# A change to a kernel

A Trainium2 kernel in raw Bass. Each change is traced through the code before it is run; then its result is given, and at the end why.

## The inputs

From the reference program:

~~~python
D_MODEL = 1024
BATCH = 1
SEQ = 1024
DEPTH = 2
HEAD_DIM = 64
GRID_W = 64
RMS_EPS = 1e-6
NEG = -1e30
A_HEADS = 8
B_HEADS = 8
DILATED_BRANCHES = ((128, 1), (512, 4), (2048, 16))
WIN_BLOCK = 128
NA_ROWS = 8
NA_COLS = 16
C_HEADS = 16
Q_LORA = 384
KV_LORA = 128
QK_NOPE = 64
QK_ROPE = 32
V_DIM = 64
ROPE_THETA = 10000.0
Q_BLOCK = 128
T5_BUCKETS = 32
T5_MAX_DIST = 1024
T5_HEADS = max(A_HEADS, C_HEADS)
D_FF = -(-8 * D_MODEL // (3 * 256)) * 256
N_EVEN = (DEPTH + 1) // 2
N_ODD = DEPTH // 2
kernel_name = "hybrid_dilated_natten_mla_encoder"
_drawn_inputs = setup_inputs
def setup_inputs(seed: int = 0) -> dict:
    key = jax.random.key(seed)
    ks = jax.random.split(key, 20)
    f32 = jnp.float32
    def w(k, shape, fan_in):
        return jax.random.normal(k, shape, f32) * (fan_in ** -0.5)
    def gain(k, shape):
        return 1.0 + 0.01 * jax.random.normal(k, shape, f32)
    mix_a_b = (A_HEADS + B_HEADS) * HEAD_DIM
    return {
        "x": jax.random.normal(ks[0], (BATCH, SEQ, D_MODEL), f32),
        "t5_table": 0.1 * jax.random.normal(ks[1], (T5_BUCKETS, T5_HEADS), f32),
        "attn_norm": gain(ks[2], (DEPTH, D_MODEL)),
        "ffn_norm": gain(ks[3], (DEPTH, D_MODEL)),
        "even_w_in": w(ks[4], (N_EVEN, D_MODEL, 3 * mix_a_b), D_MODEL),
        "na_rpb": 0.1 * jax.random.normal(ks[5], (N_EVEN, B_HEADS, 2 * NA_ROWS - 1, 2 * NA_COLS - 1), f32),
        "even_w_out": w(ks[6], (N_EVEN, mix_a_b, D_MODEL), mix_a_b),
        "odd_w_in": w(ks[7], (N_ODD, D_MODEL, Q_LORA + KV_LORA + QK_ROPE), D_MODEL),
        "mla_q_norm": gain(ks[8], (N_ODD, Q_LORA)),
        "mla_w_uq": w(ks[9], (N_ODD, Q_LORA, C_HEADS * (QK_NOPE + QK_ROPE)), Q_LORA),
        "mla_kv_norm": gain(ks[10], (N_ODD, KV_LORA)),
        "mla_w_uk": w(ks[11], (N_ODD, KV_LORA, C_HEADS * QK_NOPE), KV_LORA),
        "mla_w_uv": w(ks[12], (N_ODD, KV_LORA, C_HEADS * V_DIM), KV_LORA),
        "odd_w_out": w(ks[13], (N_ODD, C_HEADS * V_DIM, D_MODEL), C_HEADS * V_DIM),
        "ffn_w_gate": w(ks[14], (DEPTH, D_MODEL, D_FF), D_MODEL),
        "ffn_w_up": w(ks[15], (DEPTH, D_MODEL, D_FF), D_MODEL),
        "ffn_w_down": w(ks[16], (DEPTH, D_FF, D_MODEL), D_FF),
        "final_norm": gain(ks[17], (D_MODEL,)),
    }
def setup_inputs(seed=0):
    import zlib
    import numpy as np
    out = dict(_drawn_inputs(seed))
    spreads = {}
    factors = {'t5_table': 4.676,
     'attn_norm': 8.0,
     'ffn_norm': 5.646,
     'na_rpb': 4.706,
     'mla_q_norm': 8.0,
     'mla_kv_norm': 8.0,
     'final_norm': 5.748}
    for name, (base, spread) in spreads.items():
        noise = np.random.default_rng([zlib.crc32(name.encode()), seed]).standard_normal(out[name].shape)
        drawn = base * np.exp(spread * noise) if base else spread * noise
        out[name] = __import__('jax').numpy.asarray(drawn.astype(out[name].dtype))
    for name, factor in factors.items():
        out[name] = (out[name] * factor).astype(out[name].dtype)
    return out
~~~

## The kernel

This version passes the check below. Parts that the changes do not touch are left out, as marked.

~~~python
from contextlib import ExitStack
import concourse.bass as bass
from concourse import mybir
F32 = mybir.dt.float32
F32R = mybir.dt.float32r
ALU = mybir.AluOpType
ACT = mybir.ActivationFunctionType
P = 128
SEQ = 1024
DM = 1024
KT = DM // P
HALF = SEQ // 2
QB = SEQ // P
HD = 64
# ... lines 15 to 18 left out
QT, KVT, ROPE = 3, 1, 32
UQ = HD + ROPE
C_SCALE = float(UQ) ** -0.5
EPS = 1e-6
GRID = 64
NROW = 14
PADW = 128
BIG = 3.0e38
TW = SEQ + SEQ - P
REL = 2 * SEQ
NSTEP = 2 * QB
# ... lines 30 to 32 left out
TB_A = NSB * SEQ
TB_B = NSB * BW
OFF_B = TB_B + 2 * 2 * NROW * GRID
MASK_B = OFF_B + NROW * GRID
SIN = TB_A + 2 * TW
# ... lines 38 to 86 left out
def at(phase, sem, n, it=0, per=0):
    unit = 16 if sem in DMAS else 1
    v = (BASE[phase].get(sem, 0) + n) * unit
    return v if per == 0 else it * (per * unit) + v
def flipped(ap):
    return ap.rearrange("p (b c) -> p b c", c=P)[:, :, ::-1]
def blocks(ap):
    return ap.rearrange("p (b c) -> p b c", c=P)
def build(nc, x, t5, gains, w_even, rpb, w_even_out, w_odd, w_uq, w_uk, w_uv, w_odd_out, w_gate, w_up,
          w_down, eye, flip, onehot, cos, sin, mask_b, out):
    ctx = ExitStack()
    with ctx:
        def sb(name, shape, dt):
            return ctx.enter_context(nc.sbuf_tensor(name, shape, dt))
        xT = sb("xT", [P, KT * SEQ], F32)
        stage = sb("stage", [P, 2, KT * P], F32)
        row = sb("row", [P, SEQ], F32)
        rstd = sb("rstd", [P, SEQ], F32)
        hT = sb("hT", [P, 2, KT, SEQ], F32R)
        W = sb("W", [P, 3, 2, KT * P], F32R)
# ... lines 107 to 119 left out
        x3 = xT[:, :].rearrange("p (j t) -> p j t", j=KT)
# ... lines 121 to 123 left out
        def score(t, w):
            return xT[:, t % NSB * w:(t % NSB + 1) * w]
        psS = [ctx.enter_context(nc.psum_tensor(f"psS{b}", [P, SEQ], F32)) for b in range(2)]
        psD = [ctx.enter_context(nc.psum_tensor(f"psD{b}", [P, HALF], F32)) for b in range(4)]
# ... lines 128 to 131 left out
        offs = nc.dram_tensor("offs", (8 * 15, PADW), F32, kind="Internal").ap()
        names = sorted({k for _, d in PHASES for k in d}
                       | {"const", "setup", "passed", "xl0", "xl1", "xl2", "xl3", "scr", "toh"})
        S = {k: ctx.enter_context(nc.semaphore("s_" + k)) for k in names}
# ... lines 136 to 138 left out
        def whalf(w, s, k, c=P, n=P, off=0):
            return W[:, w, s, off + k * c:off + k * c + n]
        def latent_ops(e):
            q = [qk[:, 4 * e, :], qk[:, 4 * e + 1, :]]
            return q + ([qk[:, 2, :], qk[:, 3, :]] if e == 0 else [hT[:, 0, 4, :], hT[:, 1, 4, :]])
        block = ctx.enter_context(nc.Block())
        @block.sync
        def _(sp):
            sp.dma_start(xT[0:33, ONEHOT:ONEHOT + REL], onehot[:, :]).then_inc(S["toh"], 16)
# ... lines 148 to 153 left out
            sp.dma_start(xT[0:32, T5E:T5E + 16], t5[:, :]).then_inc(S["toh"], 16)
            sp.dma_start(xT[0:120, PADT + 48:PADT + 79], rpb[:, :]).then_inc(S["toh"], 16)
            sp.wait_ge(S["toh"], 48)
            sp.dma_start(offs[:, :], xT[0:120, PADT:PADT + PADW]).then_inc(S["scr"], 16)
            sp.wait_ge(S["tc"], at("load", "tc", 6))
            sp.dma_start(rel_a[:, :], xT[0:8, VREL:VREL + REL]).then_inc(S["scr"], 16)
            sp.dma_start(rel_c[:, :], xT[32:48, VREL:VREL + REL]).then_inc(S["scr"], 16)
# ... lines 161 to 164 left out
            def load(ph, n, src, it=0, per=0):
                sp.wait_ge(S["ws"], at(ph, "ws", n - 1, it, per))
                plain(sp)
                k, c = src.shape[1], src.shape[2]
                sp.dma_start(stage[:, n % 2, 0:k * c].rearrange("p (k c) -> p k c", k=k), src)\
                    .then_inc(S[f"st{n % 2}"], 16)
            def even_pair(ph, it, p, col):
                for c, first in enumerate((8 * HD, 0, 16 * HD)):
                    w = w_even[:, bass.ds(it * (2 * P) + (col + p * P + first), P)]
                    load(ph, 3 * p + c, w.rearrange("(k p) c -> p k c", p=P), it, 6)
            def rel_table(rel, e, head):
                plain(sp)
                src = bass.AP(tensor=rel.tensor, offset=head * REL, ap=[[1, P], [1, TW]])
                sp.dma_start(xT[:, TB_A + e * TW:TB_A + (e + 1) * TW], src).then_inc(S[f"tb{e}"], 16)
            sp.wait_ge(S["scr"], 48)
            sp.wait_ge(S["pk"], at("load", "pk", 1))
            sp.wait_ge(S["nl"], at("norm_a0", "nl", 16))
            with sp.Fori(0, 2, 1) as it:
                for p in range(2):
                    even_pair("attn_a", it, p, 0)
# ... lines 185 to 195 stand in the diff
                        for d in range(2):
                            src = bass.AP(tensor=offs.tensor,
                                          offset=it * (4 * 15 * PADW) + ((2 * p + e) * 15 + d) * PADW,
                                          ap=[[1, GRID], [PADW, NROW], [1, GRID]])
                            dst = xT[d * GRID:(d + 1) * GRID, OFF_B:OFF_B + NROW * GRID]
                            sp.dma_start(dst.rearrange("p (r c) -> p r c", c=GRID), src)\
                                .then_inc(S["of"], 16)
            def proj_weights(ph, w):
                sp.wait_ge(S["ws"], at(ph, "ws", 0))
                if ph == "proj_1":
                    sp.wait_ge(S["rp"], at(ph, "rp", 0))
                with sp.Fori(0, 4, 1) as it:
                    for n in range(2):
                        src = w[:, bass.ds(it * (2 * P) + n * P, P)]
                        load(ph, n, src.rearrange("(k p) c -> p k c", p=P), it, 2)
            def ffn_weights(ph, layer):
                with sp.Fori(0, NFF, 1) as it:
                    n = 0
                    for f in range(2):
                        for w in (w_gate, w_up):
                            src = w[layer, :, bass.ds(it * (2 * P) + f * P, P)]
                            load(ph, n, src.rearrange("(k p) c -> p k c", p=P), it, 6)
                            n += 1
                    for f in range(2):
                        src = w_down[layer, bass.ds(it * (2 * P) + f * P, P), :]
# ... lines 221 to 227 left out
            sp.wait_ge(S["pk"], at("norm_a1", "pk", 1))
            sp.wait_ge(S["nl"], at("norm_a1", "nl", 16))
            sp.wait_ge(S["ws"], at("attn_c", "ws", -1))
            sp.dma_start(cos_t, cos[:, :]).then_inc(S["cs"], 16)
            sp.dma_start(xT[:, SIN:SIN + SEQ], sin[:, :]).then_inc(S["cs"], 16)
            sp.wait_ge(S["kr_lo"], at("latent", "kr_lo", 2))
            uq = w_uq.rearrange("(k p) (h c) -> k p h c", p=P, c=UQ)
            with sp.Fori(0, NC_PAIRS, 1) as it:
                sp.wait_ge(S["ws"], at("attn_c", "ws", 0, it, 1))
                plain(sp)
                for k in range(QT):
                    sp.dma_start(stage[:, 0, k * P:(k + 1) * P].rearrange("p (h c) -> p h c", h=2),
                                 uq[k, :, bass.ds(it * 2, 2), 0:HD]).then_inc(S["st0"], 16)
                    o = QT * P + k * 2 * ROPE
                    sp.dma_start(stage[:, 0, o:o + 2 * ROPE].rearrange("p (h c) -> p h c", h=2),
                                 uq[k, :, bass.ds(it * 2, 2), HD:UQ]).then_inc(S["st0"], 16)
# ... lines 244 to 247 left out
                for e in range(2):
                    sp.wait_ge(S["red"], at("attn_c", "red", 8 * e - 8, it, 16))
# ... lines 250 to 258 left out
        def _(pool):
            for k, v in PRIME.items():
                pool.sem_inc(S[k], v * (16 if k in DMAS else 1))
            pool.memset(xT[0:33, T5E:T5E + 16], 1.0).then_inc(S["setup"], 1)
            pool.memset(xT[0:120, PADT:PADT + PADW], 0.0).then_inc(S["setup"], 1)
            pool.memset(ones[:, :], 1.0).then_inc(S["setup"], 1)
            pool.memset(eps[:, :], EPS).then_inc(S["setup"], 1)
            def split(ph, n, w, free, it=0, per=0, cols=KT * P, dmas=1, buf=None):
# ... lines 267 to 273 left out
                src, hi, lo = stage[:, b, 0:cols], W[:, w, 0, 0:cols], W[:, w, 1, 0:cols]
                plain(pool)
                pool.tensor_copy(hi, src).then_inc(S["whi"], 1)
                pool.wait_ge(S["whi"], at(ph, "whi", n + 1, it, per))
                pool.tensor_tensor(lo, src, hi.bitcast(F32), ALU.subtract).then_inc(S["ws"], 1)
# ... lines 279 to 286 left out
            def ffn_weights(ph):
                slots = [(0, ("sc", 0, 8)), (1, ("dn", 0, 16)), (2, ("dn", 0, 16)),
                         (0, ("sc", 2, 8)), (1, ("sc", 4, 8)), (2, ("sc", 6, 8))]
                with pool.Fori(0, NFF, 1) as it:
                    for n, (w, free) in enumerate(slots):
                        split(ph, n, w, free, it, 6)
            even_weights("attn_a")
            even_weights("attn_b")
            pool.wait_ge(S["sc"], at("proj_0", "sc", 19 - 3 - NSTEP))
# ... lines 296 to 298 left out
            pool.wait_ge(S["dn"], at("latent", "dn", 0))
            for n in range(5):
                split("latent", n, n % 3, ("sc", n - 2, 0) if n >= 3 else None,
                      cols=KT * P if n < 4 else KT * ROPE)
            pool.wait_ge(S["sc"], at("attn_c", "sc", 0))
            with pool.Fori(0, NC_PAIRS, 1) as it:
                split("attn_c", 0, 0, ("sc", 4 - 20, 20), it, 1, cols=QT * (P + 2 * ROPE) + 2 * P, dmas=8, buf=0)
            pool.wait_ge(S["sc"], at("proj_1", "sc", 4 - 20))
            proj_weights("proj_1")
            pool.wait_ge(S["sc"], at("ffn_1", "sc", 0))
# ... lines 309 to 317 stand in the diff
                return mm
            def h_of(s, k, h):
                return hT[:, s, k, h * HALF:(h + 1) * HALF]
            def mean_square(ph, tiles):
                u = 0
                for j0 in tiles:
                    for h in range(2):
                        for j in range(j0):
                            pe.wait_ge(S["sq"], at(ph, "sq", u + 1))
                            pe.matmul(psD[h][:, :], ones[:, :], row[:, (u % 2) * HALF:(u % 2 + 1) * HALF],
# ... lines 328 to 332 left out
            for c in range(4):
                mm = pe.matmul(psS[c // 2][0:8, (c % 2) * HALF:(c % 2 + 1) * HALF],
                               xT[0:33, T5E:T5E + 8], xT[0:33, ONEHOT + c * HALF:ONEHOT + (c + 1) * HALF],
                               start=True, stop=True)
            mm.then_inc(S["tv"], 1)
            for c in range(4):
                mm = pe.matmul(psD[c][0:16, :], xT[0:32, T5E:T5E + 16],
                               xT[0:32, ONEHOT + c * HALF:ONEHOT + (c + 1) * HALF], start=True, stop=True)
            mm.then_inc(S["tv"], 1)
            pe.wait_ge(S["const"], 48)
            pe.wait_ge(S["tc"], at("load", "tc", 2))
            for t in range(QB):
                pe.wait_ge(S[f"xl{t % 4}"], 16 * (t // 4 + 1))
                if t >= 2:
                    pe.wait_ge(S["xc"], at("load", "xc", t - 1))
                for j in range(KT):
                    mm = pe.transpose(psS[t % 2][:, j * P:(j + 1) * P], xin[t % 4][:, j * P:(j + 1) * P],
                                      eye_t[:, :])
                mm.then_inc(S["xt"], 1)
# ... lines 352 to 374 stand in the diff
                        pe.wait_ge(S["nm"], at(ph, "nm", u + 1, it, 16))
                        cut = (nt + 1) // 2
                        for b, (j0, j1) in enumerate(((0, cut), (cut, nt))):
                            pe.wait_ge(S["lo"], at(ph, "lo", 2 + 2 * u + b - 1, it, 34))
                            for j in range(j0, j1):
                                mm = pe.transpose(psD[b][:, (j - j0) * P:(j - j0 + 1) * P],
                                                  score(u, wide)[:, j * P:(j + 1) * P], flip_t[:, :])
                            mm.then_inc(S["tp"], 1)
                    if t >= 4 and t % 2 == 0 or t == NSTEP + 2:
                        g = (t - 4) // 2
                        if g < QB:
                            e = g // 4
                            k0, nk, _ = window((2 * g) % QB)
                            pe.wait_ge(S["lo"], at(ph, "lo", 2 + 4 * g + 4, it, 34))
                            pe.wait_ge(S["oa"], at(ph, "oa", g - 1, it, 8))
                            n = 0
                            for j in range(nk // P):
                                for s in range(2):
                                    mm = pe.matmul(psD[2 + g % 2][:, 0:256], vv[:, k0 // P + j, e, :],
                                                   PT[:, g % 2, s, j, :], start=n == 0,
                                                   stop=n == 2 * nk // P - 1)
                                    n += 1
                            mm.then_inc(S["pv"], 1)
            def turn_v(ph, it):
                pe.wait_ge(S["vt"], at(ph, "vt", 1, it, 1))
                for b in range(2):
                    pe.wait_ge(S["lo"], at(ph, "lo", b - 1, it, 34))
                    for j in range(4):
                        o = (4 * b + j) * P
                        mm = pe.transpose(psD[b][:, j * P:(j + 1) * P], row[:, o:o + P], eye_t[:, :])
                    mm.then_inc(S["tp"], 1)
            def even_operands(e, i):
                q = qk[:, 3 * e, i * P:(i + 1) * P]
                return [(q, qk[:, 3 * e + 1, :]), (q, qk[:, 3 * e + 2, :])]
            def even_phase(ph, norm, window, wide):
                with pe.Fori(0, 4, 1) as it:
                    for c, (ps, wait) in enumerate(((0, ("red", 0, 16)), (1, ("red", 0, 16)),
                                                    (0, ("kq_lo", 4, 6)))):
# ... lines 413 to 421 stand in the diff
                              {0: [("kq_lo", 6, 6)], 1: [("vt", 1, 1)]}, 1)
            even_phase("attn_a", "norm_a0", a_window, SEQ)
            even_phase("attn_b", None, b_window, BW)
            def proj(ph):
                pe.wait_ge(S["nl"], at(ph, "nl", 8))
                with pe.Fori(0, 4, 1) as it:
                    for n in range(2):
                        pe.wait_ge(S["ws"], at(ph, "ws", n + 1, it, 2))
                        pe.wait_ge(S["xa"], at(ph, "xa", n - 1, it, 2))
                        for h in range(2):
                            mm = product(psS[n], h, range(KT), lambda s, k, n=n: whalf(n, s, k), h_of)
                        mm.then_inc(S["sc"], 1)
            def ffn(ph, norm):
                with pe.Fori(0, NFF, 1) as it:
                    for f in range(2):
                        for g in range(2):
# ... lines 438 to 448 stand in the diff
                        pe.wait_ge(S["al"], at(ph, "al", 3 + h, it, 4))
                        for m in range(KT):
                            n = h * KT + m
                            pe.wait_ge(S["xa"], at(ph, "xa", n - 3, it, 16))
                            o = psD[n % 4][:, :]
                            for f in range(2):
                                c = h * HALF
                                pe.matmul(o, whalf(1 + f, 0, m), act[:, f, 0, c:c + HALF],
                                          start=f == 0, stop=False)
                                pe.matmul(o, whalf(1 + f, 0, m), act[:, f, 1, c:c + HALF],
                                          start=False, stop=False)
                                mm = pe.matmul(o, whalf(1 + f, 1, m), act[:, f, 0, c:c + HALF],
                                               start=False, stop=f == 1)
                            mm.then_inc(S["dn"], 1)
            proj("proj_0")
            pe.wait_ge(S["xa"], at("norm_f0", "xa", 0))
            mean_square("norm_f0", [KT])
            ffn("ffn_0", "norm_f0")
            pe.wait_ge(S["xa"], at("norm_a1", "xa", 0))
            mean_square("norm_a1", [KT])
            for c in range(5):
                pe.wait_ge(S["ws"], at("latent", "ws", c + 1))
# ... lines 471 to 480 stand in the diff
                qh, ql, kh, kl = latent_ops(e)
                b = slice(i * P, (i + 1) * P)
                return [(qh[0:UQ, b], kh[0:UQ, :]), (qh[0:UQ, b], kl[0:UQ, :]), (ql[0:UQ, b], kh[0:UQ, :])]
            pe.wait_ge(S["nl"], at("latent", "nl", 8))
            pe.wait_ge(S["kr_lo"], at("latent", "kr_lo", 2))
            o_r, o_k, o_v = QT * P, QT * (P + 2 * ROPE), QT * (P + 2 * ROPE) + P
            with pe.Fori(0, NC_PAIRS, 1) as it:
                ph = "attn_c"
# ... lines 489 to 498 stand in the diff
                        mm = product(psS[ps], h, ks, wop, h_of)
# ... lines 500 to 506 stand in the diff
            ffn("ffn_1", "norm_f1")
            pe.wait_ge(S["xa"], at("last", "xa", 0))
            mean_square("last", [KT])
            for t in range(QB):
                if t % 4 == 0:
                    pe.wait_ge(S["nt"], at("last", "nt", 8 * (t // 4 + 1)))
                if t >= 2:
                    pe.wait_ge(S["yc"], at("last", "yc", t - 1))
                for j in range(KT):
                    mm = pe.transpose(psS[t % 2][:, j * P:(j + 1) * P], x3[:, j, t * P:(t + 1) * P],
                                      eye_t[:, :])
                mm.then_inc(S["yt"], 1)
        @block.scalar
        def _(sc):
            def square(ph, u, src):
                sc.wait_ge(S["sqm"], at(ph, "sqm", u - 1))
                sc.activation(row[:, (u % 2) * HALF:(u % 2 + 1) * HALF], src, ACT.Square)\
                    .then_inc(S["sq"], 1)
            def root(ph, n, u, h, width):
                sc.wait_ge(S["sqm"], at(ph, "sqm", u))
                sc.activation(rstd[:, h * HALF:(h + 1) * HALF], psD[h][:, :], ACT.Sqrt,
                              bias=eps[:, 0:1], scale=1.0 / width).then_inc(S["sr"], 1)
            def keep_hi(ph, u, j, h):
                sc.wait_ge(S["nt"], at(ph, "nt", u + 1))
                sc.activation(hT[:, 0, j, h * HALF:(h + 1) * HALF], psD[2 + u % 2][:, :], ACT.Copy)\
                    .then_inc(S["nh"], 1)
            def norm(ph, keep=True):
# ... lines 534 to 546 left out
            sc.dma_start(park[:, :], xT[:, :]).then_inc(S["pk"], 16)
            norm("norm_a0")
            def attention(ph, it, window, wide, pair0):
                for t in range(NSTEP + 5):
                    if 2 <= t < NSTEP + 2:
# ... lines 552 to 555 left out
                        for b, (j0, j1) in enumerate(((0, cut), (cut, nt))):
# ... lines 557 to 559 left out
                            sc.activation(PT[:, g % 2, 0, j0:j1, q:q + P],
                                          blocks(psD[b][:, 0:(j1 - j0) * P]), ACT.Copy).then_inc(S["hi"], 1)
                    if t < NSTEP:
                        nk = window(t % QB)[1]
                        sc.wait_ge(S["red"], at(ph, "red", t + 1, it, 16))
# ... lines 565 to 578 left out
            def store_head(ph, it, g, pair0):
                e, c = g // 4, (g % 4) * 256
                sc.wait_ge(S["oa"], at(ph, "oa", g + 1, it, 8))
                sc.dma_start(heads[bass.ds(it * P + (pair0 * P + e * HD), HD), c:c + 256],
                             o_out[:, g % 2, :]).then_inc(S[f"od{g % 2}"], 16)
            def keep_v(ph, it):
                for b in range(2):
                    sc.wait_ge(S["tp"], at(ph, "tp", b + 1, it, 34))
                    sc.activation(vv[:, 4 * b:4 * b + 4, :, 0:HD],
                                  psD[b][:, :].rearrange("p (k e d) -> p k e d", k=4, e=2), ACT.Copy)\
                        .then_inc(S["hi"], 1)
            def even_phase(ph, window, wide, pair0):
                with sc.Fori(0, 4, 1) as it:
                    sc.wait_ge(S["sc"], at(ph, "sc", 1, it, 19))
                    for e in range(2):
                        for d in range(2):
                            sc.activation(qk[d * HD:(d + 1) * HD, 3 * e + 1, :],
                                          psS[0][e * HD:(e + 1) * HD, :], ACT.Copy).then_inc(S["kq_hi"], 1)
                    sc.wait_ge(S["sc"], at(ph, "sc", 2, it, 19))
                    for e in range(2):
                        sc.activation(flipped(qk[0:HD, 3 * e, :]), blocks(psS[1][e * HD:(e + 1) * HD, :]),
                                      ACT.Copy, scale=HD ** -0.5).then_inc(S["kq_hi"], 1)
                    sc.wait_ge(S["sc"], at(ph, "sc", 3, it, 19))
                    sc.activation(row[:, :], psS[0][:, :], ACT.Copy).then_inc(S["vt"], 1)
# ... lines 603 to 608 stand in the diff
                    sc.wait_ge(S[f"od{b}"], at(ph, f"od{b}", 0))
                sc.wait_ge(S["lo"], at(ph, "lo", 0))
                h3 = heads.rearrange("(j p) t -> p j t", p=P)
                for b in range(2):
                    sc.dma_start(x3[:, 4 * b:4 * b + 4, :], h3[:, 4 * b:4 * b + 4, :])\
                        .then_inc(S[f"ol{b}"], 16)
                for j in range(KT):
                    if j % 4 == 0:
                        sc.wait_ge(S[f"ol{j // 4}"], at(ph, f"ol{j // 4}", 1))
                    sc.activation(hT[:, 0, j, :], x3[:, j, :], ACT.Copy).then_inc(S["nh"], 1)
                for b in range(2):
                    sc.wait_ge(S["nl"], at(ph, "nl", 4 * b + 4))
                    sc.dma_start(x3[:, 4 * b:4 * b + 4, :],
                                 park[:, 4 * b * SEQ:(4 * b + 4) * SEQ].rearrange("p (j t) -> p j t", j=4))\
                        .then_inc(S[f"xr{b}"], 16)
            def ffn(ph):
                with sc.Fori(0, NFF, 1) as it:
                    for f in range(2):
                        for h in range(2):
                            c = slice(h * HALF, (h + 1) * HALF)
                            sc.wait_ge(S["sc"], at(ph, "sc", 4 * f + h + 1, it, 8))
                            sc.wait_ge(S["al"], at(ph, "al", 2 * f + h - 1, it, 4))
                            sc.activation(row[:, c], psS[0][:, c], ACT.Silu).then_inc(S["sl"], 1)
                        for h in range(2):
                            c = slice(h * HALF, (h + 1) * HALF)
                            sc.wait_ge(S["pr"], at(ph, "pr", 2 * f + h + 1, it, 4))
                            sc.activation(act[:, f, 0, c], row[:, c], ACT.Copy).then_inc(S["ah"], 1)
# ... lines 636 to 639 left out
            sc.wait_ge(S["xa"], at("norm_a1", "xa", 0))
            sc.dma_start(park[:, :], xT[:, :]).then_inc(S["pk"], 16)
            norm("norm_a1")
            sc.wait_ge(S["pk"], at("norm_a1", "pk", 1))
            sc.wait_ge(S["nl"], at("norm_a1", "nl", 16))
            for c in range(5):
                sc.wait_ge(S["sc"], at("latent", "sc", c + 1))
                sc.activation(x3[:, c, :], psS[c % 2][:, :], ACT.Copy).then_inc(S["raw"], 1)
            sc.wait_ge(S["raw"], at("latent", "raw", 5))
            u = n = 0
            for j0, nj in ((0, QT), (QT, KVT)):
                for h in range(2):
                    for j in range(nj):
                        square("latent", u, x3[:, j0 + j, h * HALF:(h + 1) * HALF])
                        u += 1
                    if n >= 2:
                        sc.wait_ge(S["nt"], at("latent", "nt", QT * (n - 1)))
                    root("latent", n, u, h, nj * P)
                    n += 1
                if j0 == 0:
                    for v in range(2 * QT):
                        keep_hi("latent", v, v % QT, v // QT)
            for v in range(2):
                keep_hi("latent", 2 * QT + v, QT, v)
            sc.wait_ge(S["rp"], at("latent", "rp", 4))
            for e in range(2):
                sc.activation(latent_ops(e)[2][HD:UQ, :], psS[1][0:ROPE, :], ACT.Copy)\
                    .then_inc(S["kr_hi"], 1)
# ... lines 668 to 691 stand in the diff
            norm("norm_f1")
            ffn("ffn_1")
            sc.wait_ge(S["xa"], at("last", "xa", 0))
            norm("last", keep=False)
        @block.vector
        def _(ve):
            ve.wait_ge(S["tv"], 1)
            for b in range(2):
                ve.tensor_copy(xT[0:8, VREL + b * SEQ:VREL + (b + 1) * SEQ], psS[b][0:8, :])\
                    .then_inc(S["tc"], 1)
            ve.wait_ge(S["tv"], 2)
            for c in range(4):
                ve.tensor_copy(xT[32:48, VREL + c * HALF:VREL + (c + 1) * HALF], psD[c][0:16, :])\
                    .then_inc(S["tc"], 1)
            ve.wait_ge(S["scr"], 48)
            for t in range(QB):
                ve.wait_ge(S["xt"], t + 1)
                ve.tensor_copy(x3[:, :, t * P:(t + 1) * P], blocks(psS[t % 2][:, :])).then_inc(S["xc"], 1)
            def reciprocal(ph, n, h):
                ve.wait_ge(S["sr"], at(ph, "sr", n + 1))
                r = rstd[:, h * HALF:(h + 1) * HALF]
                ve.reciprocal(r, r).then_inc(S["rr"], 1)
                ve.wait_ge(S["rr"], at(ph, "rr", n + 1))
            def scaled(ph, u, h, src, g):
                ve.scalar_tensor_tensor(psD[2 + u % 2][:, :], src[:, h * HALF:(h + 1) * HALF],
                                        gain[:, g:g + 1], rstd[:, h * HALF:(h + 1) * HALF],
                                        ALU.mult, ALU.mult).then_inc(S["nt"], 1)
            def keep_lo(ph, u, j, h):
                c = slice(h * HALF, (h + 1) * HALF)
                ve.wait_ge(S["nh"], at(ph, "nh", u + 1))
                ve.tensor_tensor(hT[:, 1, j, c], psD[2 + u % 2][:, :], hT[:, 0, j, c].bitcast(F32),
                                 ALU.subtract).then_inc(S["nl"], 1)
            def units(ph, n, u0, h, tiles, g):
                reciprocal(ph, n, h)
                for j in range(len(tiles) + 1):
                    if j < len(tiles):
                        if u0 + j >= 2:
                            ve.wait_ge(S["nl"], at(ph, "nl", u0 + j - 1))
# ... lines 730 to 732 left out
            def norm(ph, g):
# ... lines 734 to 738 left out
            def attention(ph, it, nsc, nfix, window, wide, bank0, table, ready, build):
                for t in range(NSTEP + 5):
                    if t < NSTEP:
                        e, i = t // QB, t % QB
                        _, nk, off = window(i)
# ... lines 744 to 749 left out
                        ve.tensor_tensor_reduce(score(t, wide)[:, 0:nk], psS[(t + bank0) % 2][:, 0:nk],
                                                table(e)[:, off:off + nk], -1.0, BIG, ALU.add, ALU.min,
                                                mneg[:, t % 2:t % 2 + 1]).then_inc(S["red"], 1)
                    if 2 <= t < NSTEP + 2:
# ... lines 754 to 757 left out
                        for b, (j0, j1) in enumerate(((0, cut), (cut, nt))):
                            ve.wait_ge(S["hi"], at(ph, "hi", 2 + 2 * u + b + 1, it, 34))
                            ve.tensor_tensor(PT[:, g % 2, 1, j0:j1, q:q + P],
                                             blocks(psD[b][:, 0:(j1 - j0) * P]),
                                             PT[:, g % 2, 0, j0:j1, q:q + P].bitcast(F32),
                                             ALU.subtract).then_inc(S["lo"], 1)
                    if 1 <= t <= NSTEP:
                        u = t - 1
                        nk = window(u % QB)[1]
# ... lines 767 to 771 left out
                        ve.tensor_scalar(s, s, r, None, ALU.mult).then_inc(S["nm"], 1)
                    if t == 3 and build:
                        build(1, it)
                    if t >= 5 and t % 2 == 1:
                        g = (t - 5) // 2
                        if g < QB:
                            ve.wait_ge(S["oc"], at(ph, "oc", g + 1, it, 8))
                            ve.wait_ge(S[f"od{g % 2}"], at(ph, f"od{g % 2}", g // 2, it, 4))
                            ve.tensor_tensor(o_out[:, g % 2, :], psD[2 + g % 2][0:HD, 0:256],
                                             o_lo[:, g % 2, :], ALU.add).then_inc(S["oa"], 1)
            def keep_v(ph, it):
                for b in range(2):
                    ve.wait_ge(S["hi"], at(ph, "hi", b + 1, it, 34))
                    v = vv[:, 4 * b:4 * b + 4, :, :]
                    ve.tensor_tensor(v[:, :, :, HD:P], psD[b][:, :].rearrange("p (k e d) -> p k e d", k=4, e=2),
                                     v[:, :, :, 0:HD].bitcast(F32), ALU.subtract).then_inc(S["lo"], 1)
            def even_phase(ph, window, wide, table, ready, build):
                with ve.Fori(0, 4, 1) as it:
                    if build:
                        build(0, it)
                    for e in range(2):
                        kh = qk[:, 3 * e + 1, :].bitcast(F32)
                        for d in range(2):
                            ve.wait_ge(S["kq_hi"], at(ph, "kq_hi", 2 * e + 2, it, 6))
                            ve.tensor_tensor(qk[d * HD:(d + 1) * HD, 3 * e + 2, :],
                                             psS[0][e * HD:(e + 1) * HD, :], kh[0:HD, :],
                                             ALU.subtract).then_inc(S["kq_lo"], 1)
                    for e in range(2):
                        ve.wait_ge(S["kq_hi"], at(ph, "kq_hi", 5 + e, it, 6))
                        ve.scalar_tensor_tensor(flipped(qk[HD:P, 3 * e, :]),
                                                blocks(psS[1][e * HD:(e + 1) * HD, :]), HD ** -0.5,
                                                flipped(qk[0:HD, 3 * e, :]).bitcast(F32),
                                                ALU.mult, ALU.subtract).then_inc(S["kq_lo"], 1)
# ... lines 805 to 810 left out
            def build_b(e, it):
                if e == 0:
                    ve.wait_ge(S["bm"], at("attn_b", "bm", 1))
                ve.wait_ge(S["of"], at("attn_b", "of", 2 * e + 2, it, 4))
                rows = "p (r c) -> p r c"
                off = xT[:, OFF_B:OFF_B + NROW * GRID]
                col = xT[:, MASK_B:MASK_B + GRID].unsqueeze(1).broadcast_to([P, NROW, GRID])
                ve.tensor_tensor(off_table(e)[:, 0:NROW * GRID].rearrange(rows, c=GRID),
                                 off.rearrange(rows, c=GRID), col, ALU.add).then_inc(S["bb"], 1)
# ... lines 820 to 824 left out
            even_phase("attn_b", b_window, BW, off_table,
                       lambda e, it: ve.wait_ge(S["bb"], at("attn_b", "bb", 2 * e + 2, it, 4)), build_b)
            def proj(ph):
                for j in range(KT):
                    ve.wait_ge(S["nh"], at(ph, "nh", j + 1))
                    ve.tensor_tensor(hT[:, 1, j, :], x3[:, j, :], hT[:, 0, j, :].bitcast(F32),
                                     ALU.subtract).then_inc(S["nl"], 1)
                for b in range(2):
                    ve.wait_ge(S[f"xr{b}"], at(ph, f"xr{b}", 1))
                with ve.Fori(0, 4, 1) as it:
                    for n in range(2):
                        ve.wait_ge(S["sc"], at(ph, "sc", n + 1, it, 2))
                        xm = xT[:, bass.ds(it * (2 * SEQ) + n * SEQ, SEQ)]
                        ve.tensor_tensor(xm, psS[n][:, :], xm, ALU.add).then_inc(S["xa"], 1)
            def ffn(ph):
                with ve.Fori(0, NFF, 1) as it:
                    for f in range(2):
                        for h in range(2):
                            c = slice(h * HALF, (h + 1) * HALF)
# ... lines 844 to 846 left out
                            ve.tensor_tensor(row[:, c], psS[1][:, c], row[:, c], ALU.mult)\
                                .then_inc(S["pr"], 1)
                            ve.wait_ge(S["ah"], at(ph, "ah", n, it, 4))
                            ve.tensor_tensor(act[:, f, 1, c], row[:, c], act[:, f, 0, c].bitcast(F32),
                                             ALU.subtract).then_inc(S["al"], 1)
                    for h in range(2):
                        for m in range(KT):
                            n = h * KT + m
                            ve.wait_ge(S["dn"], at(ph, "dn", n + 1, it, 16))
                            xm = x3[:, m, h * HALF:(h + 1) * HALF]
                            ve.tensor_tensor(xm, psD[n % 4][:, :], xm, ALU.add).then_inc(S["xa"], 1)
                    ve.wait_ge(S["xa"], at(ph, "xa", 16, it, 16))
            proj("proj_0")
            ve.wait_ge(S["xa"], at("norm_f0", "xa", 0))
            norm("norm_f0", 16)
            ffn("ffn_0")
            norm("norm_a1", 8)
            units("latent", 0, 0, 0, [(x3[:, j, :], j) for j in range(QT)], 40)
            units("latent", 1, QT, 1, [(x3[:, j, :], j) for j in range(QT)], 40)
# ... lines 866 to 883 stand in the diff
                ve.tensor_tensor(kl[HD:UQ, :], psS[1][0:ROPE, :], kh[HD:UQ, :].bitcast(F32), ALU.subtract)\
# ... lines 885 to 910 stand in the diff
            ve.wait_ge(S["xa"], at("norm_f1", "xa", 0))
            norm("norm_f1", 24)
            ffn("ffn_1")
            for h in range(2):
                reciprocal("last", h, h)
                for j in range(KT):
                    xm = x3[:, j, h * HALF:(h + 1) * HALF]
                    ve.scalar_tensor_tensor(xm, xm, gain[:, 32 + j:33 + j], rstd[:, h * HALF:(h + 1) * HALF],
                                            ALU.mult, ALU.mult).then_inc(S["nt"], 1)
            for t in range(QB):
# ... lines 921 to 925 left out
                ve.tensor_copy(stage[:, t % 2, :], psS[t % 2][:, :]).then_inc(S["yc"], 1)
def shape_tables(np):
    eye = np.eye(P, dtype=np.float32)
    rel = np.arange(REL) - (SEQ - 1)
# ... lines 930 to 978 left out
~~~

## The check

Each version is built for the chip and then run in the instruction-level simulator with its race detector on. The run must end, and the outputs must be finite and agree with the reference within bounds. A version can fail by a data race, a semaphore race, a deadlock, NaN or inf, wrong values, a read of memory that it has not written, or a refusal by the build. The simulator fills memory that was never written with NaN and refuses most reads of bytes that still belong to an earlier tile. The race detector takes semaphore waits and drains, with what follows from them, as order. Queue order serves between TensorE's matmuls and transposes, except in the row-tile case below; on another engine it does not order a compute instruction's write after an earlier compute instruction's read, whatever the distance. It also counts as data races, when nothing orders them, two engines on one PSUM bank and 32-partition quadrant, reads included; two matmuls from different row tiles of one tiling mode into one bank and quadrant; and two Pool instructions in which different Q7 cores both read or both write the same 16 partitions, the cores being counted from each operand's start partition. A wait on an engine's compute instruction covers its earlier compute instructions. Most reads of SBUF or PSUM bytes last written under another tensor's name are refused, padding included.

## Change 1, to the kernel above

~~~diff
--- before.py
+++ after.py
@@ -185,11 +185,10 @@
                     for e in range(2):
                         sp.wait_ge(S["red"], at("attn_a", "red", 16 * p + 8 * e - 8, it, 32))
                         rel_table(rel_a, e, it * 4 + (2 * p + e))
-            sp.wait_ge(S["lo"], at("attn_b", "lo", 0))
-            sp.dma_start(xT[:, MASK_B:MASK_B + (NROW + 1) * GRID], mask_b[:, :]).then_inc(S["bm"], 16)
             with sp.Fori(0, 2, 1) as it:
                 for p in range(2):
                     even_pair("attn_b", it, p, A_COLS)
+                    sp.wait_ge(S["lo"], at("attn_b", "lo", 0))
                     for e in range(2):
                         sp.wait_ge(S["bb"], at("attn_b", "bb", 4 * p + 2 * e, it, 8))
                         plain(sp)
@@ -309,9 +308,11 @@
             ffn_weights("ffn_1")
         @block.tensor
         def _(pe):
-            def product(ps, h, ks, wop, rhs):
+            def product(ps, h, ks, wop, rhs, norm=None):
                 o = ps[:, h * HALF:(h + 1) * HALF]
                 for n, k in enumerate(ks):
+                    if norm:
+                        pe.wait_ge(S["nl"], at(norm, "nl", KT * h + k + 1))
                     pe.matmul(o, wop(0, k), rhs(0, k, h), start=n == 0, stop=False)
                     pe.matmul(o, wop(0, k), rhs(1, k, h), start=False, stop=False)
                     mm = pe.matmul(o, wop(1, k), rhs(0, k, h), start=False, stop=n == len(ks) - 1)
@@ -352,23 +353,25 @@
             pe.wait_ge(S["setup"], 4)
             mean_square("norm_a0", [KT])
             def attention(ph, it, window, wide, operands, first, bank0):
+                def scores(t):
+                    e, i = t // QB, t % QB
+                    k0, nk, _ = window(i)
+                    for sem, n, per in first.get(t, ()):
+                        pe.wait_ge(S[sem], at(ph, sem, n, it, per))
+                    if t >= 2:
+                        pe.wait_ge(S["red"], at(ph, "red", t - 1, it, 16))
+                    ops = operands(e, i)
+                    ps = psS[(t + bank0) % 2]
+                    for c in range(0, nk, HALF):
+                        w = min(HALF, nk - c)
+                        for n, (q, k) in enumerate(ops):
+                            mm = pe.matmul(ps[:, c:c + w], q, k[:, k0 + c:k0 + c + w],
+                                           start=n == 0, stop=n == len(ops) - 1)
+                    mm.then_inc(S["sc"], 1)
+                scores(0)
                 for t in range(NSTEP + 3):
-                    if t < NSTEP:
-                        e, i = t // QB, t % QB
-                        k0, nk, _ = window(i)
-                        if t in first:
-                            for sem, n, per in first[t]:
-                                pe.wait_ge(S[sem], at(ph, sem, n, it, per))
-                        if t >= 2:
-                            pe.wait_ge(S["red"], at(ph, "red", t - 1, it, 16))
-                        ops = operands(e, i)
-                        ps = psS[(t + bank0) % 2]
-                        for c in range(0, nk, HALF):
-                            w = min(HALF, nk - c)
-                            for n, (q, k) in enumerate(ops):
-                                mm = pe.matmul(ps[:, c:c + w], q, k[:, k0 + c:k0 + c + w],
-                                               start=n == 0, stop=n == len(ops) - 1)
-                        mm.then_inc(S["sc"], 1)
+                    if t + 1 < NSTEP:
+                        scores(t + 1)
                     if 2 <= t < NSTEP + 2:
                         u = t - 2
                         nt = window(u % QB)[1] // P
@@ -413,9 +416,8 @@
                         pe.wait_ge(S["ws"], at(ph, "ws", c + 1, it, 3))
                         pe.wait_ge(S[wait[0]], at(ph, wait[0], wait[1], it, wait[2]))
                         for h in range(2):
-                            if norm and c == 0:
-                                pe.wait_ge(S["nl"], at(norm, "nl", 8 * (h + 1)))
-                            mm = product(psS[ps], h, range(KT), lambda s, k, c=c: whalf(c, s, k), h_of)
+                            mm = product(psS[ps], h, range(KT), lambda s, k, c=c: whalf(c, s, k), h_of,
+                                         norm if c == 0 else None)
                         mm.then_inc(S["sc"], 1)
                     turn_v(ph, it)
                     attention(ph, it, window, wide, even_operands,
@@ -438,11 +440,10 @@
                             n = 2 * f + g
                             pe.wait_ge(S["ws"], at(ph, "ws", n + 1, it, 6))
                             for h in range(2):
-                                if n == 0:
-                                    pe.wait_ge(S["nl"], at(norm, "nl", 8 * (h + 1)))
                                 sem = "pr" if g else "sl"
                                 pe.wait_ge(S[sem], at(ph, sem, 2 * f + h - 1, it, 4))
-                                product(psS[g], h, range(KT), lambda s, k, w=n % 3: whalf(w, s, k), h_of)\
+                                product(psS[g], h, range(KT), lambda s, k, w=n % 3: whalf(w, s, k), h_of,
+                                        norm if n == 0 else None)\
                                     .then_inc(S["sc"], 1)
                     pe.wait_ge(S["ws"], at(ph, "ws", 6, it, 6))
                     for h in range(2):
@@ -471,10 +472,9 @@
                 if c >= 2:
                     pe.wait_ge(S["raw"], at("latent", "raw", c - 1))
                 for h in range(2):
-                    if c == 0:
-                        pe.wait_ge(S["nl"], at("norm_a1", "nl", 8 * (h + 1)))
                     mm = product(psS[c % 2], h, range(KT),
-                                 lambda s, k, c=c: whalf(c % 3, s, k, P if c < 4 else ROPE), h_of)
+                                 lambda s, k, c=c: whalf(c % 3, s, k, P if c < 4 else ROPE), h_of,
+                                 "norm_a1" if c == 0 else None)
                 mm.then_inc(S["sc"], 1)
             mean_square("latent", [QT, KVT])
             def latent_pair_ops(e, i):
@@ -489,10 +489,10 @@
                 pe.wait_ge(S["ws"], at(ph, "ws", 1, it, 1))
                 pe.wait_ge(S["red"], at(ph, "red", 0, it, 16))
                 for ks, ps, wop, wait in (
-                        ((3,), 0, lambda s, k: whalf(0, s, 0, off=o_k), None),
-                        (range(QT), 1, lambda s, k: whalf(0, s, k), None),
-                        ((3,), 0, lambda s, k: whalf(0, s, 0, off=o_v), ("kq_lo", 2, 6)),
-                        (range(QT), 1, lambda s, k: whalf(0, s, k, 2 * ROPE, off=o_r), ("kq_lo", 4, 6))):
+                        (range(QT), 1, lambda s, k: whalf(0, s, k, 2 * ROPE, off=o_r), None),
+                        ((3,), 0, lambda s, k: whalf(0, s, 0, off=o_v), None),
+                        ((3,), 0, lambda s, k: whalf(0, s, 0, off=o_k), ("vt", 1, 1)),
+                        (range(QT), 1, lambda s, k: whalf(0, s, k), ("kq_lo", 2, 6))):
                     if wait:
                         pe.wait_ge(S[wait[0]], at(ph, wait[0], wait[1], it, wait[2]))
                     for h in range(2):
@@ -500,7 +500,7 @@
                     mm.then_inc(S["sc"], 1)
                 turn_v(ph, it)
                 attention(ph, it, a_window, SEQ, latent_pair_ops,
-                          {0: [("vt", 1, 1), ("kq_lo", 6, 6)]}, 0)
+                          {0: [("kq_lo", 5, 6)], 1: [("kq_lo", 6, 6)]}, 0)
             proj("proj_1")
             pe.wait_ge(S["xa"], at("norm_f1", "xa", 0))
             mean_square("norm_f1", [KT])
@@ -603,6 +603,8 @@
                     keep_v(ph, it)
                     attention(ph, it, window, wide, pair0)
             even_phase("attn_a", a_window, SEQ, 0)
+            sc.wait_ge(S["lo"], at("attn_b", "lo", 0))
+            sc.dma_start(xT[:, MASK_B:MASK_B + (NROW + 1) * GRID], mask_b[:, :]).then_inc(S["bm"], 16)
             even_phase("attn_b", b_window, BW, 4)
             def gather_heads(ph):
                 for b in range(2):
@@ -668,24 +670,24 @@
             with sc.Fori(0, NC_PAIRS, 1) as it:
                 ph = "attn_c"
                 sc.wait_ge(S["sc"], at(ph, "sc", 1, it, 20))
-                for e in range(2):
-                    sc.activation(latent_ops(e)[2][0:HD, :], psS[0][e * HD:(e + 1) * HD, :], ACT.Copy)\
-                        .then_inc(S["kq_hi"], 1)
-                sc.wait_ge(S["sc"], at(ph, "sc", 2, it, 20))
-                for e in range(2):
-                    sc.activation(flipped(latent_ops(e)[0][0:HD, :]), blocks(psS[1][e * HD:(e + 1) * HD, :]),
-                                  ACT.Copy, scale=C_SCALE).then_inc(S["kq_hi"], 1)
-                sc.wait_ge(S["sc"], at(ph, "sc", 3, it, 20))
-                sc.activation(row[:, :], psS[0][:, :], ACT.Copy).then_inc(S["vt"], 1)
-                sc.wait_ge(S["sc"], at(ph, "sc", 4, it, 20))
                 sc.activation(rstd[0:HD, :], psS[1][0:HD, :], ACT.Copy, scale=C_SCALE)\
                     .then_inc(S["ra"], 1)
+                sc.wait_ge(S["sc"], at(ph, "sc", 2, it, 20))
+                sc.activation(row[:, :], psS[0][:, :], ACT.Copy).then_inc(S["vt"], 1)
                 keep_v(ph, it)
                 sc.wait_ge(S["rp"], at(ph, "rp", 4, it, 4))
                 for e in range(2):
                     sc.activation(flipped(latent_ops(e)[0][HD:UQ, :]),
                                   blocks(psS[1][e * ROPE:(e + 1) * ROPE, :]), ACT.Copy)\
                         .then_inc(S["kq_hi"], 1)
+                sc.wait_ge(S["sc"], at(ph, "sc", 3, it, 20))
+                for e in range(2):
+                    sc.activation(latent_ops(e)[2][0:HD, :], psS[0][e * HD:(e + 1) * HD, :], ACT.Copy)\
+                        .then_inc(S["kq_hi"], 1)
+                sc.wait_ge(S["sc"], at(ph, "sc", 4, it, 20))
+                for e in range(2):
+                    sc.activation(flipped(latent_ops(e)[0][0:HD, :]), blocks(psS[1][e * HD:(e + 1) * HD, :]),
+                                  ACT.Copy, scale=C_SCALE).then_inc(S["kq_hi"], 1)
                 attention(ph, it, a_window, SEQ, 0)
             gather_heads("proj_1")
             sc.wait_ge(S["xa"], at("norm_f1", "xa", 0))
@@ -866,18 +868,18 @@
             units("latent", 2, 2 * QT, 0, [(x3[:, QT, :], QT)], 43)
             units("latent", 3, 2 * QT + 1, 1, [(x3[:, QT, :], QT)], 43)
             swap = [(i + ROPE // 2) % ROPE for i in range(ROPE)]
-            def rotate(ph, it, per, src, n):
+            def rotate(ph, it, per, src, n, temp):
                 plain(ve)
-                ve.stream_shuffle(row[0:n, :], src, swap).then_inc(S["rp"], 1)
+                ve.stream_shuffle(temp[0:n, :], src, swap).then_inc(S["rp"], 1)
                 ve.tensor_tensor(psS[1][0:n, :], src, cos_t[0:n, :], ALU.mult).then_inc(S["rp"], 1)
                 ve.wait_ge(S["rp"], at(ph, "rp", 2, it, per))
-                ve.tensor_tensor(row[0:n, :], row[0:n, :], xT[0:n, SIN:SIN + SEQ], ALU.mult)\
+                ve.tensor_tensor(temp[0:n, :], temp[0:n, :], xT[0:n, SIN:SIN + SEQ], ALU.mult)\
                     .then_inc(S["rp"], 1)
                 ve.wait_ge(S["rp"], at(ph, "rp", 3, it, per))
-                ve.tensor_tensor(psS[1][0:n, :], psS[1][0:n, :], row[0:n, :], ALU.add).then_inc(S["rp"], 1)
+                ve.tensor_tensor(psS[1][0:n, :], psS[1][0:n, :], temp[0:n, :], ALU.add).then_inc(S["rp"], 1)
             ve.wait_ge(S["cs"], at("latent", "cs", 2))
             ve.wait_ge(S["raw"], at("latent", "raw", 5))
-            rotate("latent", 0, 0, x3[0:ROPE, 4, :], ROPE)
+            rotate("latent", 0, 0, x3[0:ROPE, 4, :], ROPE, row)
             for e in range(2):
                 ve.wait_ge(S["kr_hi"], at("latent", "kr_hi", 2))
                 kh, kl = latent_ops(e)[2:]
@@ -885,26 +887,26 @@
                     .then_inc(S["kr_lo"], 1)
             with ve.Fori(0, NC_PAIRS, 1) as it:
                 ph = "attn_c"
+                ve.wait_ge(S["ra"], at(ph, "ra", 1, it, 1))
+                rotate(ph, it, 4, rstd[0:HD, :], HD, score(0, SEQ))
                 for e in range(2):
                     ve.wait_ge(S["kq_hi"], at(ph, "kq_hi", 1 + e, it, 6))
+                    qh, ql = latent_ops(e)[:2]
+                    ve.tensor_tensor(flipped(ql[HD:UQ, :]), blocks(psS[1][e * ROPE:(e + 1) * ROPE, :]),
+                                     flipped(qh[HD:UQ, :]).bitcast(F32), ALU.subtract)\
+                        .then_inc(S["kq_lo"], 1)
+                keep_v(ph, it)
+                for e in range(2):
+                    ve.wait_ge(S["kq_hi"], at(ph, "kq_hi", 3 + e, it, 6))
                     kh, kl = latent_ops(e)[2:]
                     ve.tensor_tensor(kl[0:HD, :], psS[0][e * HD:(e + 1) * HD, :], kh[0:HD, :].bitcast(F32),
                                      ALU.subtract).then_inc(S["kq_lo"], 1)
                 for e in range(2):
-                    ve.wait_ge(S["kq_hi"], at(ph, "kq_hi", 3 + e, it, 6))
+                    ve.wait_ge(S["kq_hi"], at(ph, "kq_hi", 5 + e, it, 6))
                     qh, ql = latent_ops(e)[:2]
                     ve.scalar_tensor_tensor(flipped(ql[0:HD, :]), blocks(psS[1][e * HD:(e + 1) * HD, :]),
                                             C_SCALE, flipped(qh[0:HD, :]).bitcast(F32),
                                             ALU.mult, ALU.subtract).then_inc(S["kq_lo"], 1)
-                keep_v(ph, it)
-                ve.wait_ge(S["ra"], at(ph, "ra", 1, it, 1))
-                rotate(ph, it, 4, rstd[0:HD, :], HD)
-                for e in range(2):
-                    ve.wait_ge(S["kq_hi"], at(ph, "kq_hi", 5 + e, it, 6))
-                    qh, ql = latent_ops(e)[:2]
-                    ve.tensor_tensor(flipped(ql[HD:UQ, :]), blocks(psS[1][e * ROPE:(e + 1) * ROPE, :]),
-                                     flipped(qh[HD:UQ, :]).bitcast(F32), ALU.subtract)\
-                        .then_inc(S["kq_lo"], 1)
                 attention(ph, it, 20, 4, a_window, SEQ, 0, rel_table,
                           lambda e, it: ve.wait_ge(S[f"tb{e}"], at("attn_c", f"tb{e}", 1, it, 1)), None)
             proj("proj_1")
~~~

### Trace

1. Hunks, in order.
   - sync: the `mask_b` DMA leaves this queue. `wait_ge(lo, attn_b 0)` moves inside the loop, after `even_pair("attn_b")`.
   - tensor `product`: an optional per-k wait on `nl`.
   - tensor `attention`: `scores(t + 1)` is issued ahead of the transposes of u = t-2. Touches psS and `sc`.
   - tensor `even_phase`, `ffn`, latent: the `nl` waits move into `product`.
   - tensor attn_c: the products are reordered to rope (psS[1]), v (psS[0]), k (psS[0], waits `vt` 1), q (psS[1], waits `kq_lo` 2). `first` changes.
   - scalar: it gains the mask DMA behind `lo`. attn_c order becomes `ra`, `vt`, `keep_v`, rope `kq_hi`, k `kq_hi`, q `kq_hi`.
   - vector: `rotate` takes a `temp`, which is `score(0, SEQ)` in attn_c. The low parts run in the new order.

2. Mask DMA. Could it overwrite bytes still in use by attn_a? Scalar waits for `lo` at its attn_b base, so all attn_a low parts are done. Each `lo` waits `hi`, each `hi` belongs to a transpose whose `tp` precedes it, and `red` comes earlier on vector. The table reads and score reads of attn_a are therefore over. Vector still waits `bm` 1 in `build_b`. Scalar has already issued every `hi` that the last `lo` needs, so no cycle forms.

3. Sync loop. `even_pair("attn_b")` can now run while attn_a finishes. Load n waits `ws` n-1, which frees stage slot n%2. The pool lines that free W for the even phases are left out. The offset DMAs into OFF_B still follow the `lo` wait. The wait has a constant target and `lo` only grows, so later trips pass at once.

4. `product` with `norm`. For h = 0 the targets are 1..8, for h = 1 they are 9..16. `units` works through j inside one half, and `keep_lo` increments `nl` once per unit, with u = 8h + j. Target KT*h + k + 1 therefore covers exactly tile k of half h. Later norm writes go to other columns of hT, to rstd and to psD[2] and psD[3], while the products write psS. For psS[0] in the first phase, the products also sit behind the mean-square matmuls in TensorE order. This hunk holds.

5. `attention` on TensorE. Trip t = 0: scores(0), scores(1). Trip t = 2: scores(3) waits `red` 2, then the transpose of u = 0. Trip t = 14: scores(15) waits `red` 14; at t = 15 none is issued.
   Can scores(t+1) block something that its own wait needs? It waits `red` t, that is the reduction of index t-1. Vector reaches that after trip t-2, whose `lo` is u = t-4 (transposed in PE trip t-2) and whose output add uses pv from PE trip t-3 or earlier. All of those are already issued.
   Score slots: SIN + SEQ must fit in 8192 columns, and SIN = NSB*1024 + 3840, so NSB is at most 3. If it is 3, reduction t reuses the slot of t-3, and vector passed `lo` of t-3 in its previous trip, behind `hi` and so behind `tp`. Lines 744 to 749 are left out.

6. attn_c, `rotate` with `score(0, SEQ)`, columns 0..1023. In trip 0 those held x3[:, 0, :], whose readers finished before `nl` latent 8, which TensorE waits for before the product that gives `ra`. In later trips, slot 0 held t = 15; its transpose lies ahead of product 1 in TensorE order, and `ra` covers product 1. Is the later `red` write of slot 0 ordered after the last read by `rotate`? Vector waits `kq_hi` 1, and scalar issues that after `rp` 4, so yes. Both SBUF operands start at partition 0, and the final add takes only one PSUM input.

7. attn_c, the cross-engine order, trip it = 0, counts relative to the bases.
   TensorE: product 1 (rope) gives `sc` 1. Product 2 (v) gives `sc` 2. Product 3 waits `vt` 1 and gives `sc` 3. Product 4 waits `kq_lo` 2. Only after the four-entry loop does `turn_v(ph, it)` come, which issues the transposes that raise `tp` to 1 and 2.
   Scalar: waits `sc` 1, gives `ra` 1. Waits `sc` 2, copies row, gives `vt` 1. Then `keep_v(ph, it)`, whose first line is `sc.wait_ge(S["tp"], at(ph, "tp", b + 1, it, 34))`, that is `tp` 1.
   Vector: waits `ra` 1, rotates, giving `rp` 4. Then it waits `kq_hi` 1.

8. Who can supply each missing count?
   - `kq_lo` 1 and 2 come from vector's rope low parts, behind `kq_hi` 1 and 2.
   - `kq_hi` 1 and 2 come from scalar's two flipped rope copies, which stand after `keep_v` and the `rp` 4 wait.
   - `keep_v` needs `tp` 1.
   - `tp` 1 comes from `turn_v`, behind product 4.
   - Product 4 needs `kq_lo` 2.
   That is a closed ring: TensorE at `kq_lo`, scalar at `tp`, vector at `kq_hi`.

9. Could an earlier `tp` satisfy the wait? One attention trip gives 2 × 16 transposes, `turn_v` gives 2, total 34, matching the stride. With the phase base equal to everything issued before, `tp` 1 of this trip can only be the first `turn_v` increment. Could `kq_lo` 2 be met early? A trip gives 2 (rope) + 2 (k) + 2 (q) = 6, matching its stride, and `at` is the same function that the old order used for `kq_lo` 2. Neither target has another source. In the old order scalar issued the k and q `kq_hi` before `keep_v`, and the rope product needed `kq_lo` 4 only, so `turn_v` was reachable.

10. Remaining pieces. `first` = {0: `kq_lo` 5, 1: `kq_lo` 6}: scores(0) uses e = 0, whose q low part is the fifth increment, and writes psS[0]. scores(1) writes psS[1], which q low part 6 has finished reading. The counts fit but are never reached.

11. Weighing: the phases before attn_c show no fault in the printed lines. The ring in step 8 stands on every schedule, in the first attn_c trip, and engine speed does not alter it. The forecast is a deadlock, with TensorE, scalar and vector waiting on each other.

Verdict before the run: it deadlocks (chance of passing: 2 in 100).

### Result

The version deadlocked.

~~~text
DeadlockException: Deadlock detected!
simulate(): machine quiescent with 42 timeline(s) still parked — deadlock:
  core 0 I-3486: parked on SemWait { wait: SyncWait { sync_type: semaphore, id: 110, ant_name: Some("s_kq_lo"), wait_mode: sem_ge_reg, wait_value: None, wait_reg: Some("PE_tmp_3483") }, receive_overhead_ns: 29 }
  core 0 I-3503: parked
~~~

## Trying a fix

Step 8 found this fault. The message's `s_kq_lo` wait, with register `PE_tmp_3483`, fits TensorE at product 4; the remaining parked entries are cut. With TensorE's order and waits kept, scalar must issue `kq_hi` 1 and 2 without needing `tp` 1. Moving its `keep_v` behind them keeps the new product order.

~~~diff
--- before.py
+++ after.py
@@ -675,5 +675,4 @@
                 sc.wait_ge(S["sc"], at(ph, "sc", 2, it, 20))
                 sc.activation(row[:, :], psS[0][:, :], ACT.Copy).then_inc(S["vt"], 1)
-                keep_v(ph, it)
                 sc.wait_ge(S["rp"], at(ph, "rp", 4, it, 4))
                 for e in range(2):
@@ -681,4 +680,5 @@
                                   blocks(psS[1][e * ROPE:(e + 1) * ROPE, :]), ACT.Copy)\
                         .then_inc(S["kq_hi"], 1)
+                keep_v(ph, it)
                 sc.wait_ge(S["sc"], at(ph, "sc", 3, it, 20))
                 for e in range(2):
~~~

The rope copies now need only `sc` 2 and `rp` 4, so `kq_lo` 2, product 4 and `turn_v` follow. `keep_v` then gets `tp`, before the k copies. Vector's order already matches, and its `hi` wait puts `kq_lo` 3 after TensorE's wait for 2. Every count per trip stays. The remaining risk is a race hidden until now, in the reused score slot or in the left-out weight and attention lines. Chance of passing: 85 in 100.

The patched version passed the check.

The run confirms that the printed check now passes; the patched version was not run on a chip. The patch cures the ring. It keeps the new product order. Scalar's `keep_v` now stands behind `rp` 4 and both rope copies, and gives up nothing that could have run: with `turn_v` behind product 4, `tp` 1 cannot come before both rope copies. By the printed lines, `turn_v(ph, it)` could instead stand before product 3, where its own `vt` wait serves; that placement was not run. No run tested the other hunks alone.

## Why change 1 failed

The rule is from the code: each engine meets its waits in program order, so an increment must not stand on its queue behind a wait that it helps to satisfy. Before the change, scalar issued the k and q copies ahead of `keep_v`, and the last product asked only for their low parts. The Trainium skill's page on debugging hangs lists an unsatisfiable set of semaphore waits as a cause. A chip would hang too (not run).

The trace in hindsight. The forecast was right, and by the true cause. Step 8 decided it, and step 9 removed the remaining doubt, since 32 + 2 = 34 and 2 + 2 + 2 = 6 leave no early increment. Step 3 leaned on left-out pool lines and step 5 on left-out vector lines. The patched version keeps the look-ahead `scores`, the moved mask DMA and `score(0, SEQ)` as scratch, so the check accepts them together.

To carry over. When a change reorders products and their evacuation on several engines, list for each wait the increment that serves it and what stands ahead of that increment on its own queue, including helper calls left in place such as `turn_v` and `keep_v`.
